# A change to a kernel

A Trainium2 kernel in raw Bass. Each change is traced through the code before it is run; then its result is given, and at the end why.

## The inputs

From the reference program:

~~~python
D_MODEL = 1024
BATCH = 1
SEQ = 256
DEPTH = 2
HEAD_DIM = 64
ATTN_Q_HEADS = 8
ATTN_KV_HEADS = 2
ATTN_GROUP = ATTN_Q_HEADS // ATTN_KV_HEADS
ATTN_WIDTH = ATTN_Q_HEADS * HEAD_DIM
ATTN_KV_WIDTH = ATTN_KV_HEADS * HEAD_DIM
WINDOW = 128
ATTN_BLOCK = 128
RWKV_HEADS = 8
RWKV_WIDTH = RWKV_HEADS * HEAD_DIM
DECAY_LORA = 64
ICLR_LORA = 64
GATE_LORA = 128
RWKV_SIZES = (RWKV_WIDTH, RWKV_WIDTH, RWKV_WIDTH, DECAY_LORA, ICLR_LORA, GATE_LORA)
RWKV_COLS = sum(RWKV_SIZES)
RWKV_LN_EPS = 64e-5
RET_HEADS = 8
RET_WIDTH = RET_HEADS * HEAD_DIM
RET_CHUNK = 128
ROPE_BASE = 10000.0
N_BRANCH = 3
IN_SIZES = (ATTN_WIDTH, ATTN_KV_WIDTH, ATTN_KV_WIDTH, RWKV_COLS,
            RET_WIDTH, RET_WIDTH, RET_WIDTH, RET_WIDTH, N_BRANCH * D_MODEL)
IN_WIDTH = sum(IN_SIZES)
D_FF = -((-8 * D_MODEL) // (3 * 256)) * 256
NORM_EPS = 1e-6
DEPTH_2 = 1
MIX_WIDTH = D_MODEL
MLSTM_WIDTH = MIX_WIDTH // 2
MLSTM_HEADS = 4
MLSTM_HEAD_DIM = MLSTM_WIDTH // MLSTM_HEADS
MLSTM_CHUNK = 128
def setup_inputs(seed=0):
    out = dict(first_inputs(seed))
    for name, value in second_inputs(seed + 1).items():
        if name != "x":
            out[name + "_2"] = value
    return out
def setup_inputs(seed=0):
    import zlib
    import numpy as np
    out = dict(_drawn_inputs(seed))
    spreads = {}
    factors = {'attn_q_norm_g': 8.0,
     'attn_k_norm_g': 8.0,
     'attn_sinks': 29.424,
     'rwkv_w2': 8.0,
     'rwkv_k_k': 7.343,
     'rwkv_k_a': 4.51,
     'rwkv_lnx_g': 4.644,
     'rwkv_lnx_b': 4.991,
     'b_ada_2': 2.696,
     'g_mix_2': 5.49,
     'conv_qk_b_2': 34.292,
     'mlstm_norm_g_2': 8.0,
     'conv_hy_b_2': 3.012,
     'hy_freq_2': 5.851,
     'hyena_norm_g_2': 8.0,
     'g_ffn_2': 5.645,
     'g_final_2': 8.007}
    for name, (base, spread) in spreads.items():
        noise = np.random.default_rng([zlib.crc32(name.encode()), seed]).standard_normal(out[name].shape)
        drawn = base * np.exp(spread * noise) if base else spread * noise
        out[name] = jnp.asarray(drawn.astype(out[name].dtype))
    for name, factor in factors.items():
        out[name] = (out[name] * factor).astype(out[name].dtype)
    return out
~~~

## The kernel

This version passes the check below. Parts that the changes do not touch are left out, as marked.

~~~python
import math
from contextlib import ExitStack
import numpy as np
import concourse.bass as bass
import concourse.mybir as mybir
from concourse.alu_op_type import AluOpType as ALU
F32 = mybir.dt.float32
U32 = mybir.dt.uint32
F32R = mybir.dt.float32r
ACT = mybir.ActivationFunctionType
AX = mybir.AxisListType.X
P = 128
T = 256
TT = T // P
# ... lines 15 to 17 left out
HD = 64
# ... lines 19 to 32 left out
H2, DH2 = 4, 128
EXPERTS, CAP, F_E = 16, 32, 2048
IN2 = 3600
RING, SLOT = 3, 4096
# ... lines 37 to 82 left out
D_CS, D_CI, D_MASK, D_Z, D_SEL, D_IOTA, D_TOK, D_NT = 0, 1024, 2048, 3072, 3328, 3840, 4096, 4098
D_WORK, D_N = 3840, 4100
P2_GMIX, P2_GFFN, P2_GFIN, P2_BIN, P2_BG, P2_CQW, P2_CQB, P2_CHW, P2_CHB, P2_MN, P2_HBIAS, P2_HN, P2_HY = (
# ... lines 86 to 92 left out
def layer_constants():
# ... lines 94 to 98 left out
    half = HD // 2
    same = p // HD == f // HD
    c[:, C_PERM:C_PERM + P] = np.where(same & (p == f + half), -1.0, 0) + np.where(same & (p == f - half), 1.0, 0)
    for kv in range(2):
        c[:, C_DUP + kv * P:C_DUP + (kv + 1) * P] = p == kv * HD + f % HD
    inv = (1.0 / (np.float32(10000.0) ** (np.arange(half, dtype=np.float32) * np.float32(2.0) / HD))).astype(np.float32)
    ang = np.arange(T, dtype=np.float32)[None, :] * inv[:, None]
    c[:, C_COS:C_COS + T] = np.tile(np.cos(ang), (P // half, 1))
    c[:, C_SIN:C_SIN + T] = np.tile(np.sin(ang), (P // half, 1))
# ... lines 108 to 111 left out
    for n, keep in enumerate([p > f, p <= f, p < f, p <= f]):
# ... lines 113 to 123 left out
def second_constants():
# ... lines 125 to 141 left out
    for h in range(H2):
# ... lines 143 to 158 left out
def pack_second(a):
    rows = lambda v: np.concatenate([v, np.zeros((P - v.shape[0],) + v.shape[1:], v.dtype)], axis=0)
    b = a["b_in_2"][0]
    bias = np.concatenate([b[:2048], b[2064:]])
    parts = [columns(a["g_mix_2"][0]), columns(a["g_ffn_2"][0]), columns(a["g_final_2"]), columns(bias),
             rows(b[2048:2064].reshape(4, H2).T),
# ... lines 165 to 168 left out
def build(nc, io):
    ctx = ExitStack()
    with ctx:
# ... lines 172 to 195 left out
        bias = sb("bias", [P, 4])
        PS = ctx.enter_context(nc.psum_tensor("PS", [P, 8, 512], F32))
# ... lines 198 to 209 left out
        def banks(at, n, *dims):
            v = PS[:, at:at + n, :].rearrange("p a b -> p (a b)")
            if dims:
                m = 1
                for d in dims:
                    m *= d
                v = v[:, 0:m]
            if len(dims) == 2:
                v = v.rearrange("p (a b) -> p a b", b=dims[1])
            if len(dims) == 3:
                v = v.rearrange("p (a b c) -> p a b c", b=dims[1], c=dims[2])
            return v
        ident, ones, bd = con[:, C_ID:C_ID + P], con[:, C_ONES:C_ONES + P], con[:, C_BD:C_BD + P]
        perm = con[:, C_PERM:C_PERM + P]
        epsc, lnxc, onec = bias[:, 0:1], bias[:, 1:2], bias[:, 2:3]
# ... lines 225 to 292 left out
            return START + LAYER_BLOCKS * l + q + 1
        def bank(l, q):
            return (LAYER_BLOCKS * l + q) % 2
        def full(l, n):
            return 32 * (LAYER_SLOTS // RING * l + n // RING + 1)
        def every_other(x, lev, odd):
            m = 1 << lev
            if len(x.shape) == 2:
                return x.rearrange("p (a s m) -> p a s m", s=2, m=m)[:, :, odd, :]
            return x.rearrange("p u (a s m) -> p u a s m", s=2, m=m)[:, :, :, odd, :]
        def hrow(h):
            return slice(HD * (h % 2), HD * (h % 2) + HD)
        def matrix(t, h):
            return HEADS * t + HEADS // 2 * (h % 2) + h // 2
        c2 = w_(12288, D_WORK)
        c3 = cond.rearrange("p k n -> p (k n)")[:, 0:D_N - D_WORK]
        p2 = w_(16384, P2_N)
        wrt = lora[:, 256:384].rearrange("p (k e) -> p k e", e=EXPERTS)
        hyw1, hyw2 = lora[0:33, 384:448], lora[0:64, 448:512]
        ARG, TRN = lora[0:64, 512:768], lora[0:64, 768:1024]
        CS, CI = (c2[:, c:c + 1024].rearrange("p (a s n) -> p a s n", s=2, n=T) for c in (D_CS, D_CI))
        MASK2 = c2[:, D_MASK:D_MASK + 1024]
        FILT, KF = w_(0, TT, 4, 512), w_(4096, TT, 2, 2, 512)
        HYW3, DELTA = w_(8192, 2048), w_(10240, 2048)
        YF = w_(10240, TT, 2, 512)
        TMP = w_(8192, 4, 512)
        WIN = proj[:, 56:60, :].rearrange("p a b -> p (a b)").rearrange("p (a b) -> p a b", b=512)
        ZTOK = WIN
        E2, EMS, NUM = w_(0, 2, TT, T), w_(1024, 2, T), w_(1536, 2, T)
        HS2, LF, BB = w_(2048, H2, T), w_(3072, 2, T), w_(3584, 2, T)
        VT2 = proj[:, 48:52, :].rearrange("p a b -> p (a b)").rearrange("p (a b) -> p a b", b=512)
        G4 = proj[:, 52:56, :]
        AA, NM, EMR, ZER = (proj[:, b:b + 2, :] for b in (0, 2, 4, 6))
        ACOL = small[:, 0:16].rearrange("p (d t h) -> p d t h", t=TT, h=H2)
        gs1, gs2 = small[:, 16:24], small[:, 24:32]
        QK2, HX2 = proj[:, 28:36, :], proj[:, 36:48, :]
        tok_high, tok_low = rounded("tok_high", "proj", 0, [TT, D]), rounded("tok_low", "proj", 49 * T, [TT, D])
        XS = proj[:, 8:24, :].rearrange("p e (k s) -> p e k s", s=CAP)
        XSE = proj[:, 24, :].rearrange("p (k s) -> p k s", s=CAP)
        PICK = rounded("pick", "proj", 25 * T, [TT, 512])
        GE = proj[:, 29, :]
        flat = lambda a: proj[:, a:a + 2, :].rearrange("p a b -> p (a b)")
        HSE, HE, HTE, YE = flat(32), flat(34), flat(36), flat(38)
        AFF = proj[0:EXPERTS, 40, :]
        DIAG = flat(42)
        LOG = proj[:, 44, 0:32].rearrange("p (t e) -> p t e", e=EXPERTS)
        VAL, IDXU, IDXF = proj[0:EXPERTS, 45, 0:32], proj[0:EXPERTS, 45, 32:64], proj[0:EXPERTS, 45, 64:96]
        REP = proj[0:EXPERTS, 46, :].rearrange("p (a r s) -> p a r s", r=4, s=CAP)
        IG = proj[:, 47, 0:32].rearrange("p (a e) -> p a e", e=EXPERTS)
        ST4 = proj[:, 47, 32:64]
        ZERO = proj[:, 48, 0:P]
        SQ2, STD2, RSTD2 = proj[:, 48:56, :], proj[:, 40, :], proj[:, 41, :]
        E2F = w_(0, 4, T)
        G_STAT = stat[:, 0:4 * TT]
        more_slots = w_(0, 4, SLOT)
        YE2 = flat(30)
# ... lines 349 to 357 left out
        names2 = """two_loaded f_hid f_arg f_sin f_abs f_win f_h f_filt f_sum kf_ready kf_out
            sq2 ss2 std2 h2_ready act2 dve2 conv_ready conv_act gate_rows ln_rows rows_ready em_rows
            m_tr m_out m_s m_em m_emo m_arg m_exp m_w m_num m_h
            z_tr z_out u2_ready yf_ready yt_ready z_ready2 r_sq r_ss r_std r_rs r_wide cat_ready
# ... lines 362 to 365 left out
        S = {n: again[i - 1] if 0 < i <= len(again) else sem(n) for i, n in enumerate(names2)}
        (two_loaded, f_hid, f_arg, f_sin, f_abs, f_win, f_h, f_filt, f_sum, kf_ready, kf_out,
         sq2, ss2, std2, h2_ready, act2, dve2, conv_ready, conv_act, gate_rows, ln_rows, rows_ready, em_rows,
         m_tr, m_out, m_s, m_em, m_emo, m_arg, m_exp, m_w, m_num, m_h,
         z_tr, z_out, u2_ready, yf_ready, yt_ready, z_ready2, r_sq, r_ss, r_std, r_rs, r_wide, cat_ready,
# ... lines 371 to 383 left out
        def second_sync(sp, load, by_rows):
            for n in range(TWO_SLOTS):
                if n < RING:
                    sp.wait_ge(block_done, BASE2 - (RING - 1 - n))
                elif n < 8:
                    sp.wait_ge(block_done, BASE2 + 2 * (n - RING + 1))
                else:
                    sp.wait_ge(block_done, BASE2 + 12 + 2 * ((n - 8) // 2))
                s = n % RING
                if n < 8:
                    at, cols = IN2_ORDER[n]
                    by_rows(io["w_in_2"][0][:, at:at + cols], s, cols)
                else:
                    s, half = out_place(n - 8), n % 2
                    by_rows(io["w_out_2"][0][:, 256 * (n - 8):256 * (n - 7)], s, 256, ring[:, s, 2048 * half:2048 * (half + 1)])
            def expert_load(e, n, m):
                if n < 8:
                    w = io[("w_gate_2", "w_up_2")[n // 4]][0][e]
                    rows, cols = 2 * P, F_E
                    w = w[rows * (n % 4):rows * (n % 4 + 1), :]
                else:
                    cols = D
                    w = io["w_down_2"][0][e][4 * P * (n - 8):4 * P * (n - 7), :]
                by_rows(w, None, cols, expert_slot(m), place_full(m))
            def expert_half(e, dh, m):
                w = io["w_down_2"][0][e][8 * P:16 * P, 512 * dh:512 * (dh + 1)]
                by_rows(w, None, 512, expert_slot(m), place_full(m))
            for m in range(PAIR * EXPERT_SLOTS):
# ... lines 412 to 418 stand in the diff
                    sp.wait_ge(block_done, BASE2 + 18)
                elif m == 7:
                    sp.wait_ge(block_done, BASE2 + 20)
                elif m >= RING_E:
                    sp.wait_ge(expert_slots, EXPERT_SLOTS + m - RING_E + 1)
                    sp.sem_inc(slot_freed, 1)
                expert_load(m // EXPERT_SLOTS, m % EXPERT_SLOTS, m)
            with sp.Fori(1, EXPERTS // PAIR - 1) as pair:
                for m in range(PAIR * EXPERT_SLOTS):
                    sp.wait_ge(expert_slots, PAIR * EXPERT_SLOTS * pair + EXPERT_SLOTS + m - RING_E + 1)
                    sp.sem_inc(slot_freed, 1)
                    expert_load(PAIR * pair + m // EXPERT_SLOTS, m % EXPERT_SLOTS, m)
            for m in range(PAIR * EXPERT_SLOTS):
                sp.wait_ge(expert_slots, EXPERT_SLOTS * (EXPERTS - PAIR) + EXPERT_SLOTS + m - RING_E + 1)
                sp.sem_inc(slot_freed, 1)
                e, n = EXPERTS - PAIR + m // EXPERT_SLOTS, m % EXPERT_SLOTS
                if e == EXPERTS - 1 and n >= 10:
                    expert_half(e, n - 10, m)
                else:
                    expert_load(e, n, m)
            y = io["yT"].rearrange("(k p) t -> p k t", p=P)
            for half in range(2):
                k = slice(4 * half, 4 * half + 4)
                sp.wait_ge(h2_ready, 2 * KD + 1 + half)
                sp.dma_start(y[:, k, :], hT[:, k, :]).then_inc(out_done, 16)
            sp.wait_ge(out_done, 32)
        def second_pool(pool):
            pool.wait_ge(layer_go, LAYERS)
        def second_tensor(pe):
# ... lines 448 to 455 left out
            def four_columns(bank, src, signal):
                for b in range(4):
                    for t in range(TT):
                        c = TT * b + t
                        mm = nt.matmul(PS[:, bank, c:c + 1], src[:, b, P * t:P * (t + 1)], ones[:, 0:1], start=True, stop=True)
                mm.then_inc(signal, 1)
            def four_rows(bank, n):
                pe.wait_ge(r_rs, n)
                for b in range(4):
                    for t in range(TT):
                        c, at = TT * b + t, T * (b % 2) + P * t
                        mm = nt.transpose(PS[:, bank + b // 2, at:at + P], G_STAT[:, c:c + 1].broadcast_to([P, P]), ident)
                mm.then_inc(r_wide, 1)
# ... lines 469 to 480 left out
            def project(lo, hi, scaled=None):
                for q in range(lo, hi):
                    n, half = q // 2, q % 2
                    s, cols = n % RING, IN2_ORDER[n][1]
                    if half == 0:
                        pe.wait_ge(ring_full[s], FULL2 + 32 * (n // RING + 1))
                    m = cols // 4
                    product(q, lambda b, k: ring[:, s, cols * k + m * (2 * half + b):cols * k + m * (2 * half + b + 1)],
# ... lines 489 to 496 left out
            def filter_spectra(lo, hi):
                for i in range(lo, hi):
                    o, s, kt = i // 4, i // 2 % 2, i % 2
                    if i >= 4:
                        pe.wait_ge(kf_out, i - 3)
                    for t in range(TT):
                        mm = nt.matmul(PS[:, 4 + i % 4, :], CS[:, t, s, P * kt:P * (kt + 1)], FILT[:, t, 2 * o + s, :], start=(t == 0), stop=(t == 1))
# ... lines 504 to 520 left out
            def mlstm():
                pe.wait_ge(act2, 8)
                pe.wait_ge(kf_out, 8)
                for t in range(TT):
                    for b in range(H2):
# ... lines 526 to 529 left out
                for d in range(2):
                    for t in range(TT):
                        at = 4 * (2 * d + t)
                        mm = nt.transpose(PS[:, 5, at:at + 4], AA[0:H2, d, P * t:P * (t + 1)], ident[0:H2, 0:H2])
                mm.then_inc(m_tr, 1)
                pe.wait_ge(em_rows, 1)
                pe.wait_ge(conv_act, 1)
                pe.wait_ge(m_out, 3)
                for h in range(H2):
                    if h:
                        pe.wait_ge(m_h, h)
                    sel = c2[0:H2, D_SEL + P * h:D_SEL + P * (h + 1)]
                    nt.matmul(PS[:, 3, :], sel, NM[0:H2, :, :].rearrange("p a b -> p (a b)"), start=True, stop=True)
                    nt.matmul(PS[:, 4, :], sel, EMR[0:H2, :, :].rearrange("p a b -> p (a b)"), start=True, stop=True).then_inc(m_em, 1)
                    for j in range(TT):
                        mm = nt.matmul(PS[:, 2, T * j:T * (j + 1)], QK2[:, 4 + h, P * j:P * (j + 1)], QK2[:, h, :], start=True, stop=True)
                    mm.then_inc(m_s, 1)
                    project(9 + 2 * h, 10 + 2 * h)
                    pe.wait_ge(m_w, h + 1)
                    for d in range(2):
                        for j in range(TT):
                            nt.matmul(PS[:, 5, T * d:T * (d + 1)], VT2[:, j, P * h:P * (h + 1)], E2[:, d, j, :], start=(j == 0), stop=(j == 1))
                    for d in range(2):
                        for j in range(TT):
                            mm = nt.matmul(PS[:, 6, T * d:T * (d + 1)], ones, E2[:, d, j, :], start=(j == 0), stop=(j == 1))
                    mm.then_inc(m_num, 1)
                    if h < H2 - 1:
# ... lines 557 to 570 stand in the diff
                    for kt in range(TT):
                        if o == 0 and kt == 1:
                            pe.wait_ge(m_h, H2)
                        for s in range(2):
                            for t in range(TT):
                                mm = nt.matmul(PS[:, 2 + 2 * kt + s, :], CS[:, t, s, P * kt:P * (kt + 1)], ZTOK[:, t, :], start=(t == 0), stop=(t == 1))
                        mm.then_inc(u2_ready, 1)
                    if o == 0:
                        pe.wait_ge(r_sq, 1)
                        four_columns(0, E2F, r_ss)
                    for i, (b, n) in enumerate([(b, n) for n in range(4) for b in (0, 2)] + [(b, n) for b in (1, 3) for n in range(4)]):
                        if b == 0 and n % 2 == 0:
                            pe.wait_ge(yf_ready, TT * o + n // 2 + 1)
                        if o == 0 and i == 8:
# ... lines 585 to 591 stand in the diff
                def weight(n, b, k):
                    at = 2048 * (n % 2) + 256 * k + P * b
                    return ring[:, out_place(n), at:at + P]
                def loaded(n):
                    pe.wait_ge(ring_full[out_place(n)], out_full(n))
                def part(q, b, lo, hi):
                    for k in range(lo, hi):
                        mm = nt.matmul(PS[:, q % 2, T * b:T * (b + 1)], weight(q - 16, b, k), hT[:, k, :], start=(k == 0), stop=(k == KD - 1))
                    return mm
                pe.wait_ge(act2, 16)
                pe.wait_ge(cat_ready, 1)
                for q in (16, 17):
                    loaded(q - 16)
                    part(q, 0, 0, 4)
                four_rows(2, 2)
                pe.wait_ge(cat_ready, 2)
                for q in (16, 17):
                    part(q, 0, 4, KD)
                    part(q, 1, 0, KD).then_inc(block_done, 1)
                for n in (2, 3):
                    loaded(n)
                    product(16 + n, lambda b, k: weight(n, b, k), lambda k: hT[:, k, :], KD)
            def route():
                for t in range(TT):
                    for k in range(KD):
# ... lines 617 to 733 left out
                first_expert()
                expert(1, 0, 1)
                with pe.Fori(1, EXPERTS // PAIR - 1) as pair:
                    for par in range(PAIR):
                        expert(PAIR * pair + par, pair, par)
                expert(EXPERTS - 2, EXPERTS // PAIR - 1, 0)
                last_expert()
            norm_sums(1)
            project_beside_filters()
            mlstm()
            hyena()
            out()
            pe.sem_inc(expert_slots, EXPERT_SLOTS)
            norm_sums(2)
            route()
            experts()
        def second_scalar(act):
            na = nc.scalar
            def root(n):
                act.wait_ge(ss2, n)
                na.activation(STD2, PS[:, 2, 0:T], ACT.Sqrt, bias=epsc, scale=1.0 / D).then_inc(std2, 1)
            def shifted(n, shift):
                for k in range(KD):
                    act.wait_ge(h2_scaled, KD * (n - 1) + k + 1)
                    na.activation(hT[:, k, :], hT[:, k, :], ACT.Identity, bias=mod[:, shift + k:shift + k + 1]).then_inc(h2_ready, 1)
            def four_roots(n):
                act.wait_ge(r_ss, n)
                na.activation(G_STAT, PS[:, 2 * (n - 1), 0:4 * TT], ACT.Sqrt, bias=epsc, scale=1.0 / P).then_inc(r_std, 1)
            act.wait_ge(par_loaded, 16 * LAYERS)
            act.wait_ge(lora_loaded, 16 * LAYERS)
            act.dma_start(c2, io["constants_2"][:, 0:D_WORK]).then_inc(two_loaded, 16)
            act.dma_start(c3, io["constants_2"][:, D_WORK:D_N]).then_inc(two_loaded, 16)
            act.dma_start(wrt, io["router"]).then_inc(two_loaded, 16)
            act.dma_start(hyw1, io["hy_w1_2"][0]).then_inc(two_loaded, 16)
            act.dma_start(hyw2, io["hy_w2_2"][0]).then_inc(two_loaded, 16)
            act.dma_start(HYW3[0:64, :], io["hy_w3_2"][0]).then_inc(two_loaded, 16)
            act.dma_start(DELTA, io["hy_deltas_2"].partition_broadcast(P).rearrange("p o n -> p (o n)")).then_inc(two_loaded, 16)
            def proj_out(lo, hi):
                for q in range(lo, hi):
                    act.wait_ge(block_done, BASE2 + q + 1)
                    at = IN2_BLOCKS[q // 2]
                    for b in range(2):
                        if at is None:
                            n = 2 * (q % 2) + b
                            ins = na.activation(G4[0:H2, n, :], PS[0:H2, q % 2, T * b:T * (b + 1)], ACT.Identity,
                                                bias=p2[0:H2, P2_BG + n:P2_BG + n + 1])
                        else:
                            n = at + 2 * (q % 2) + b
                            ins = na.activation(proj[:, n, :], PS[:, q % 2, T * b:T * (b + 1)], ACT.Sigmoid if at == 12 else ACT.Identity,
                                                bias=p2[:, P2_BIN + n:P2_BIN + n + 1])
                    ins.then_inc(act2, 1)
            def filter_windows(lo, hi):
                for i in range(lo, hi):
                    c, t = i // 2, i % 2
                    if i >= 2:
                        act.wait_ge(f_filt, i - 1)
                    na.activation(WIN[:, i % 2, :], DELTA[:, 512 * c:512 * (c + 1)], ACT.Exp, scale=c3[:, D_NT - D_WORK + t:D_NT - D_WORK + t + 1]).then_inc(f_win, 1)
            def filter_spectra(lo, hi):
                for i in range(lo, hi):
                    o, s, kt = i // 4, i // 2 % 2, i % 2
                    act.wait_ge(kf_ready, i + 1)
                    na.activation(KF[:, kt, o, s, :], PS[:, 4 + i % 4, :], ACT.Copy).then_inc(kf_out, 1)
# ... lines 796 to 812 left out
            na.activation(LF[0:H2], LF[0:H2], ACT.Exp, scale=-1.0).then_inc(ln_rows, 1)
            act.wait_ge(ln_rows, 1)
            na.activation(LF[0:H2], LF[0:H2], ACT.Ln, bias=onec[0:H2, :]).then_inc(ln_rows, 1)
# ... lines 816 to 822 left out
            na.activation(EMR[0:H2], EMR[0:H2], ACT.Exp, scale=-1.0).then_inc(em_rows, 1)
            for h in range(H2):
# ... lines 825 to 829 left out
            for o in range(2):
# ... lines 831 to 833 left out
                if o == 0:
                    act.wait_ge(m_h, H2)
                    na.activation(E2F, HS2, ACT.Square).then_inc(r_sq, 1)
# ... lines 837 to 848 left out
            for k in range(KD):
                act.wait_ge(xs_psum, k + 1)
                na.activation(XS[:, :, k, :], banks(4 + k % 4, 1, EXPERTS, CAP), ACT.Copy).then_inc(xs_out, 1)
# ... lines 852 to 859 left out
        def second_vector(dve):
            nv = nc.vector
            count = [0]
            def link(ins):
                count[0] += 1
                ins.then_inc(vec2, 1)
                dve.wait_ge(vec2, count[0])
# ... lines 867 to 876 left out
            def sine_argument(n):
                dve.wait_ge(f_hid, n + 1)
                link(nv.tensor_scalar(ARG, PS[0:64, 3, T * n:T * (n + 1)], p2[0:64, P2_HY + n:P2_HY + n + 1], p2[0:64, P2_HY + 2:P2_HY + 3], ALU.add, ALU.mult))
# ... lines 880 to 904 left out
            def conv(dst, src, w, b, lo, hi, blocks):
                tap = lambda i, j: p2[:, w + blocks * j + i:w + blocks * j + i + 1]
                u = lambda i: proj[:, src + i, :]
                for i in range(lo, hi):
                    ins = nv.tensor_scalar(dst[:, i, :], u(i), tap(i, 1), p2[:, b + i:b + i + 1], ALU.mult, ALU.add)
# ... lines 910 to 921 left out
            def mlstm():
                f = G4[0:H2, 1::2, :]
                i_ = G4[0:H2, 0::2, :]
                lf, bb, aa, nm, emr, zer = (a[0:H2] for a in (LF, BB, AA, NM, EMR, ZER))
# ... lines 926 to 944 left out
                for h in range(H2):
# ... lines 946 to 948 left out
                            ins = nv.tensor_scalar(E2[:, d, j, :], PS[:, 3, T * d:T * (d + 1)], ACOL[:, d, j, h:h + 1], 0.0, ALU.add, ALU.min)
                    ins.then_inc(m_arg, 1)
                    dve.wait_ge(m_exp, h + 1)
                    link(nv.tensor_tensor(e1, e1, MASK2, ALU.mult))
                    dve.wait_ge(m_s, h + 1)
                    e3 = E2.rearrange("p d j t -> p d (j t)")
                    nv.scalar_tensor_tensor(e3, PS[:, 2, :].unsqueeze(1).broadcast_to([P, 2, 512]), DH2 ** -0.5, e3, ALU.mult, ALU.mult)\
                        .then_inc(m_w, 1)
                    lo, hi = max(4 * h - 2, 0), min(4 * h + 2, 12)
                    dve.wait_ge(act2, 8 + hi // 2)
                    conv(HX2, 16, P2_CHW, P2_CHB, lo, hi, 12)
                    if h == H2 - 1:
                        dve.sem_inc(z_conv, 1)
                    dve.wait_ge(m_num, h + 1)
                    dve.wait_ge(m_emo, h + 1)
                    ems = EMS.rearrange("p a b -> p (a b)")
                    num = NUM.rearrange("p a b -> p (a b)")
                    link(nv.scalar_tensor_tensor(num, PS[:, 6, :], -1.0, ems, ALU.mult, ALU.max))
                    link(nv.tensor_tensor(num, PS[:, 6, :], num, ALU.max))
                    link(nv.reciprocal(num, num))
                    link(nv.tensor_tensor(num, PS[:, 5, :], num, ALU.mult))
                    nv.tensor_tensor(HS2[:, h, :], NUM[:, 0, :], NUM[:, 1, :], ALU.add).then_inc(m_h, 1)
            def group_roots(n):
                dve.wait_ge(r_std, n)
                nv.reciprocal(G_STAT, G_STAT).then_inc(r_rs, 1)
            def group_norm(n, x, gain, at, gate):
                dve.wait_ge(r_wide, n)
                wide = banks(2 * (n - 1), 2, 4, T)
                for b in range(4):
                    ins = nv.scalar_tensor_tensor(hT[:, at + b, :], x[:, b, :], p2[:, gain + b:gain + b + 1], wide[:, b, :], ALU.mult, ALU.mult)
                if gate is not None:
                    link(ins)
                    ins = nv.tensor_tensor(hT[:, at:at + 4, :], hT[:, at:at + 4, :], gate, ALU.mult)
                ins.then_inc(cat_ready, 1)
            def hyena():
                z = HX2[:, 8:12, :]
                dve.wait_ge(m_h, H2)
                for o in range(2):
                    for kt in range(TT):
                        dve.wait_ge(u2_ready, TT * o + kt + 1)
                        x, f = PS[:, 2 + 2 * kt:4 + 2 * kt, :], KF[:, kt, o, :, :]
                        for n, (a, b) in enumerate(((0, 0), (1, 1), (0, 1), (1, 0))):
                            ins = nv.tensor_tensor(TMP[:, n, :], x[:, a, :], f[:, b, :], ALU.mult)
                        link(ins)
                        nv.tensor_tensor(YF[:, kt, 0, :], TMP[:, 0, :], TMP[:, 1, :], ALU.subtract)
                        nv.tensor_tensor(YF[:, kt, 1, :], TMP[:, 2, :], TMP[:, 3, :], ALU.add).then_inc(yf_ready, 1)
                        dve.wait_ge(yf_ready, TT * o + kt + 1)
                    if o == 0:
# ... lines 997 to 1010 stand in the diff
                for b in range(2):
                    k = 2 * n + b
                    ins = nv.scalar_tensor_tensor(xT[:, k, :], PS[:, bank, T * b:T * (b + 1)], mod[:, gate + k:gate + k + 1], xT[:, k, :],
                                                  ALU.mult, ALU.add)
                ins.then_inc(signal, 1)
            def low_tokens(lo, hi):
                for i in range(lo, hi):
                    t, c = i // 2, slice(512 * (i % 2), 512 * (i % 2) + 512)
                    dve.wait_ge(tok2_out, i + 1)
                    nv.tensor_tensor(tok_low[:, t, c], PS[:, 4 + i, :], tok_high[:, t, c].bitcast(F32), ALU.subtract).then_inc(tok2_low, 1)
            def route():
                m, s = ST4[:, 0:TT], ST4[:, TT:2 * TT]
                wide = lambda a: a.unsqueeze(2).broadcast_to([P, TT, EXPERTS])
                dve.wait_ge(rt_logit, 1)
                lg = banks(2, 1, TT, EXPERTS)
                link(nv.tensor_reduce(m, lg, AX, ALU.max))
                nv.tensor_tensor(LOG, lg, wide(m), ALU.subtract).then_inc(rt_max, 1)
                low_tokens(0, 2)
                dve.wait_ge(rt_exp, 1)
                link(nv.tensor_reduce(s, LOG, AX, ALU.add))
                link(nv.reciprocal(s, s))
                nv.tensor_tensor(LOG, LOG, wide(s), ALU.mult).then_inc(rt_prob, 1)
                low_tokens(2, 4)
                dve.wait_ge(rt_tr, 1)
# ... lines 1035 to 1041 left out
                for a, src in enumerate((IDXF, VAL)):
# ... lines 1043 to 1056 left out
            def experts():
# ... lines 1058 to 1085 left out
                for n, b in enumerate((6, 7, 0, 1)):
# ... lines 1087 to 1093 left out
            link(nv.scalar_tensor_tensor(gs1, mod[:, 8:16], 1.0, p2[:, P2_GMIX:P2_GMIX + KD], ALU.add, ALU.mult))
            link(nv.scalar_tensor_tensor(gs2, mod[:, 32:40], 1.0, p2[:, P2_GFFN:P2_GFFN + KD], ALU.add, ALU.mult))
# ... lines 1096 to 1108 left out
            for k in range(KD):
                ins = nv.scalar_tensor_tensor(hT[:, k, :], xT[:, k, :], p2[:, P2_GFIN + k:P2_GFIN + k + 1], RSTD2, ALU.mult, ALU.mult)
# ... lines 1111 to 1114 left out
        def _(sp):
            def load(slot, pieces, landed=None):
                for dst, src in pieces:
                    sp.dma_start(dst, src).then_inc(ring_full[slot] if landed is None else landed, 16)
# ... lines 1119 to 1125 left out
            for l in range(LAYERS):
                for n in range(LAYER_SLOTS):
                    if n >= RING:
                        sp.wait_ge(block_done, START + LAYER_BLOCKS * l + SLOT_DONE[n - RING])
                    else:
                        sp.wait_ge(block_done, START + LAYER_BLOCKS * l - (RING - 1 - n))
                    sp.sem_inc(slot_freed, 1)
# ... lines 1133 to 1135 left out
                    elif n < N_PROJ // 2:
                        by_rows(io["w_in"][l][:, IN_ORDER[n]:IN_ORDER[n] + 512], s, 512)
                        if l + n == 0:
                            sp.dma_start(con[:, :], io["constants"]).then_inc(con_loaded, 16)
# ... lines 1140 to 1151 left out
            second_sync(sp, load, by_rows)
        @block.gpsimd
        def _(pool):
            pool.memset(bias[:, 0:1], EPS).then_inc(bias_set, 1)
            pool.memset(bias[:, 1:2], LNX_EPS).then_inc(bias_set, 1)
            pool.memset(bias[:, 2:3], 1.0).then_inc(bias_set, 1)
            for l in range(LAYERS):
# ... lines 1159 to 1167 left out
                for n, at in enumerate((B_RQ, B_RK)):
# ... lines 1169 to 1178 left out
        def _(pe):
# ... lines 1180 to 1271 left out
            def project(l, lo, hi):
                for q in range(lo, hi):
                    s, half = q // 2 % RING, q % 2
                    if half == 0:
                        pe.wait_ge(ring_full[s], full(l, q // 2))
                    product(l, q, lambda b, k: ring[:, s, 512 * k + P * (2 * half + b):512 * k + P * (2 * half + b + 1)],
# ... lines 1278 to 1295 left out
            def head_rows(bank, wide, blocks, signal):
                for b in range(blocks):
                    for t in range(TT):
                        at = T * (b % 2) + P * t
                        mm = nt.transpose(PS[:, bank + b // 2, at:at + P], wide[:, b, P * t:P * (t + 1)], ident)
# ... lines 1301 to 1331 left out
            def rwkv_decayed():
                pe.wait_ge(gram_in, 1)
                for n, src in enumerate((AT, KK)):
# ... lines 1335 to 1358 left out
            def rwkv_grams(t):
# ... lines 1360 to 1367 left out
                for h in range(HEADS):
                    bk = 2 + h % 2 + 2 * (h // 2 % 2)
# ... lines 1370 to 1372 left out
                    nt.matmul(PS[:, bk, 0:P], AT[o, b, cols], AR[o, b, t, 1, :], start=True, stop=True)
                    nt.matmul(PS[:, bk, P:3 * P], KK[o, b, cols], AR[o, b, t, :, :].rearrange("p a b -> p (a b)"),
                              start=True, stop=True).then_inc(gram_ready, 1)
            def rwkv_levels(l):
# ... lines 1377 to 1379 left out
                for lev in range(BASE_LEVEL, LEVELS):
                    last = lev == LEVELS - 1
                    for pair in range(0, GROUPS, 2):
# ... lines 1383 to 1390 left out
                        for g in (pair, pair + 1):
# ... lines 1392 to 1395 left out
                            for i in range(4):
                                bk, c = 2 + 2 * (g % 2) + i // 2, 2 * P * (i % 2)
                                w, q = W1S[:, 4 * (g % 2) + i, :], Q1[:, 4 * g + i, :]
                                mm = nt.matmul(every_other(PS[:, bk, c:c + P], lev, 1), q, every_other(w, lev, 1), start=True, stop=True)
                                if not last:
                                    mm = nt.matmul(every_other(PS[:, bk, c + P:c + 2 * P], lev, 0), w, every_other(q, lev, 0),
# ... lines 1402 to 1447 left out
            def attention(l):
# ... lines 1449 to 1466 left out
                for r, (t, heads) in enumerate(ROUNDS):
# ... lines 1468 to 1470 left out
                    for n, h in enumerate(heads):
# ... lines 1472 to 1482 left out
                    for n, h in enumerate(heads):
# ... lines 1484 to 1488 left out
            def rwkv_norm_and_retention(l):
                def scores(lo, hi):
                    for i in range(lo, hi):
                        h = SCORE_HEADS[i]
                        o, b, bk = hrow(h), h // 2, 2 + h % 2 + 2 * (h // 2 % 2)
                        if i >= 4:
                            pe.wait_ge(rs_out, i - 3)
                        nt.matmul(PS[:, bk, 0:T], proj[o, B_RK + b, 0:P], proj[o, B_RQ + b, :], start=True, stop=True)
                        nt.matmul(PS[:, bk, T:T + P], proj[o, B_RK + b, P:T], proj[o, B_RQ + b, P:T], start=True, stop=True)\
# ... lines 1498 to 1516 left out
                for h in range(HEADS):
# ... lines 1518 to 1520 left out
                    bk, c = 2 + b // 2, T * (b % 2)
                    nt.matmul(PS[o, bk, c:c + T], VRET[:, 0, HD * h:HD * (h + 1)], SM[:, h, 0:T], start=True, stop=False)
                    mm = nt.matmul(PS[o, bk, c + P:c + T], VRET[:, 1, HD * h:HD * (h + 1)], SM[:, h, T:T + P], start=False, stop=True)
# ... lines 1524 to 1622 left out
        def _(act):
# ... lines 1624 to 1642 left out
            def norm_root(m):
                act.wait_ge(ss_ready, m + 1)
                na.activation(STD, PS[:, 2, 0:T], ACT.Sqrt, bias=epsc, scale=1.0 / D).then_inc(std_ready, 1)
# ... lines 1646 to 1649 left out
            def lora_outputs():
                for n, (dst, col) in enumerate(((X1, PL_W0), (AT, PL_A0))):
                    act.wait_ge(lora_done, n + 1)
                    for b in range(HB):
                        na.activation(dst[:, b, :], PS[:, 2 + 2 * n + b // 2, T * (b % 2):T * (b % 2 + 1)], ACT.Sigmoid,
                                      bias=par[:, col + b:col + b + 1]).then_inc(lora_out, 1)
# ... lines 1656 to 1658 left out
            def rwkv_prep():
                act.wait_ge(kk_ss, 1)
                na.activation(KK_STAT, PS[:, 2, 0:4 * HB], ACT.Sqrt).then_inc(kk_std, 1)
# ... lines 1662 to 1664 left out
            def rwkv_exponentials():
                act.wait_ge(cum_ready, 2)
                na.activation(X1[:, :, :], X1[:, :, :], ACT.Exp, scale=-KAPPA).then_inc(exps_ready, 1)
                na.activation(X3[:, :, :], X2[:, :, :], ACT.Exp, scale=-KAPPA).then_inc(exps_ready, 1)
                act.wait_ge(exps_ready, 2)
                na.activation(X2[:, :, :], X2[:, :, :], ACT.Exp, scale=KAPPA).then_inc(exps_ready, 1)
                na.activation(MIDE, MID[:, :, 1], ACT.Exp, scale=-KAPPA).then_inc(exps_ready, 1)
# ... lines 1672 to 1680 left out
            def rwkv_chunk(t):
# ... lines 1682 to 1684 left out
                for odd in range(2):
                    na.activation(RHS[:, odd::2, :], banks(6 + odd, 1, HB, HD), ACT.Copy).then_inc(rhs_out, 1)
# ... lines 1687 to 1689 left out
                na.activation(Y[:, :, P * t:P * (t + 1)], banks(3, 1, HB, P), ACT.Copy).then_inc(y_out, 1)
            def rwkv_norm():
# ... lines 1692 to 1695 left out
                na.activation(LN_STAT, PS[:, 6, 0:4 * HB], ACT.Sqrt, bias=lnxc, scale=1.0 / HD).then_inc(ln_std, 1)
            def attention(l):
                act.wait_ge(att_ss, 1)
                na.activation(ATT_STAT, PS[:, 2, 0:4 * (HB + 1)], ACT.Sqrt, bias=epsc, scale=1.0 / HD).then_inc(att_std, 1)
# ... lines 1700 to 1704 left out
                for r, (t, heads) in enumerate(ROUNDS):
# ... lines 1706 to 1710 left out
                    na.activation(PT[:, :, :].rearrange("p a b -> p (a b)"), banks(6, 2), ACT.Copy).then_inc(pt_out, 1)
# ... lines 1712 to 1716 left out
            def retention():
                act.wait_ge(oc_psum, 1)
                na.activation(proj[:, B_RQ:B_RQ + HB, :].rearrange("p a b -> p (a b)"), banks(2, 2), ACT.Copy).then_inc(oc_out, 1)
                act.wait_ge(oc_ss, 1)
                na.activation(OC_STAT, PS[:, 2, 0:4 * HB], ACT.Sqrt, bias=epsc, scale=1.0 / HD).then_inc(oc_std, 1)
# ... lines 1722 to 1742 left out
            act.dma_start(p2, io["params_2"]).then_inc(two_loaded, 16)
            act.wait_ge(bias_set, 3)
            na.activation(bias[:, 3:4], bias[:, 2:3], ACT.Copy)
# ... lines 1746 to 1793 left out
        def _(dve):
            nv = nc.vector
            count = [0]
            def link(ins):
                count[0] += 1
                ins.then_inc(vec_order, 1)
                dve.wait_ge(vec_order, count[0])
# ... lines 1801 to 1805 left out
            def widened(wide, stat):
                c = stat.shape[1]
                w = wide.rearrange("p b t -> p (b t)").rearrange("p (c n) -> p c n", n=HD)
# ... lines 1809 to 1836 left out
            def scaled_tile(l, q):
                dve.wait_ge(block_done, done(l, q))
                nv.tensor_tensor(proj[:, 2 * q:2 * q + 2, :], banks(bank(l, q), 1, 2, T), rstd_wide, ALU.mult).then_inc(dve_taken, 1)
# ... lines 1840 to 1852 left out
            def rwkv_prep(l):
# ... lines 1854 to 1878 left out
                link(nv.tensor_tensor(KK, banks(2, 2, HB, T), KK, ALU.mult))
# ... lines 1880 to 1894 left out
            def rwkv_triangles(t):
# ... lines 1896 to 1898 left out
                for n in range(2):
                    nv.copy_predicated(LM[:, HEADS * t + 4 * n:HEADS * t + 4 * n + 4, :], mask, banks(4 + 2 * t + n, 1, 4, P)).then_inc(l_taken, 1)
# ... lines 1901 to 1946 left out
            def rwkv_levels(l):
                ada_rows(l, 0)
                for lev in range(BASE_LEVEL, LEVELS):
                    at = C_LVL + P * (lev - BASE_LEVEL)
                    lm = con[:, at:at + P].unsqueeze(1).broadcast_to([P, 4, P])
                    for pair in range(0, GROUPS, 2):
                        for g in (pair, pair + 1):
                            dve.wait_ge(w1_ready, GROUPS * (lev - BASE_LEVEL) + g + 1)
                            nv.tensor_tensor(W1S[:, 4 * (g % 2):4 * (g % 2) + 4, :], banks(6 + g % 2, 1, 4, P), lm, ALU.mult).then_inc(w1_masked, 1)
                        ada_rows(l, (lev - BASE_LEVEL) * 2 + pair // 2 + 1)
                        for g in (pair, pair + 1):
                            dve.wait_ge(dq_ready, GROUPS * (lev - BASE_LEVEL) + g + 1)
                            add = banks(2 + 2 * (g % 2), 2, 4, 2 * P)
                            for side, q in enumerate((Q0, Q1) if lev < LEVELS - 1 else (Q0,)):
# ... lines 1961 to 1981 left out
            def attention(l):
# ... lines 1983 to 1988 left out
                nv.tensor_tensor(r, banks(2, 2, HB, T), v, ALU.mult).then_inc(bonus_out, 1)
# ... lines 1990 to 2004 left out
                nv.scalar_tensor_tensor(q, q, par[:, PL_QN:PL_QN + 1], banks(2, 2, HB, T), ALU.mult, ALU.mult).then_inc(att_qk, 1)
# ... lines 2006 to 2008 left out
                for rnd, (t, heads) in enumerate(ROUNDS):
                    n, w = len(heads), P * (t + 1)
                    s = SCO.rearrange("p (a b) -> p a b", b=w)
                    wide = lambda a: a[:, 0:n].unsqueeze(2).broadcast_to([P, n, w])
# ... lines 2013 to 2018 left out
                    link(nv.scalar_tensor_tensor(s, banks(2, 2, n, w), HD ** -0.5, mask.unsqueeze(1).broadcast_to([P, n, w]), ALU.mult, ALU.add))
                    link(nv.tensor_reduce(MX[:, 0:n], s, AX, ALU.max))
                    link(nv.tensor_tensor(MM[:, 0:n], MX[:, 0:n], sink, ALU.max))
                    link(nv.tensor_tensor(s, s, wide(MM), ALU.subtract))
# ... lines 2023 to 2029 left out
                    nv.tensor_tensor(s, s, wide(SUM), ALU.mult).then_inc(p_ready, 1)
# ... lines 2031 to 2034 left out
            def rotation(l, n):
# ... lines 2036 to 2039 left out
                link(nv.tensor_tensor(ROT, banks(4, 2, HB, T), sin, ALU.mult))
                dve.wait_ge(pool_made, n + 1)
                nv.tensor_tensor(x, x, ROT, ALU.add).then_inc(rot_out, 1)
            def rwkv_norm_and_retention(l):
# ... lines 2044 to 2052 left out
                link(nv.scalar_tensor_tensor(Y, banks(6, 2, HB, T), -1.0 / HD, Y, ALU.mult, ALU.add))
# ... lines 2054 to 2062 left out
                link(nv.tensor_tensor(Y, banks(6, 2, HB, T), Y, ALU.mult))
# ... lines 2064 to 2075 left out
                nv.tensor_tensor(o, GATED, banks(2, 2, HB, T), ALU.mult).then_inc(oc_ready, 1)
                mix(l, 1, 3, 4)
                low_weights(l, S_OUT)
            def mix(l, br, lo, hi):
                for i in range(lo, hi):
# ... lines 2081 to 2084 left out
                    ps = banks(bank(l, q), 1, 2, T)
# ... lines 2086 to 2100 left out
            def residual(l, q0, n, blocks, next_slots, m, gain):
                for i in range(n):
                    dve.wait_ge(block_done, done(l, q0 + i))
                    x = xT[:, blocks * i:blocks * (i + 1), :]
                    nv.tensor_tensor(x, x, banks(bank(l, q0 + i), 1, blocks, T), ALU.add).then_inc(dve_taken, 1)
# ... lines 2106 to 2115 left out
            def ffn(l):
                for n in range(N_FFN // 2):
# ... lines 2118 to 2120 left out
                    if n == 0:
                        nv.tensor_tensor(x, banks(bank(l, Q_FFN + 1), 1, 2, T), rstd_wide, ALU.mult).then_inc(dve_taken, 1)
# ... lines 2123 to 2125 left out
                    else:
                        dve.wait_ge(act_taken, taken_at(l, Q_FFN + 2 * n))
                        nv.tensor_tensor(x, banks(bank(l, Q_FFN + 1), 1, 2, T), silu, ALU.mult).then_inc(dve_taken, 1)
# ... lines 2129 to 2151 left out
            for l in range(LAYERS):
# ... lines 2153 to 2180 left out
                nv.tensor_tensor(SILU[:, 0, :].rearrange("p (a b) -> p a b", b=T), banks(bank(l, Q_FFN), 1, 2, T), rstd_wide, ALU.mult)\
# ... lines 2182 to 2222 left out
~~~

## The check

Each version is built for the chip and then run in the instruction-level simulator with its race detector on. The run must end, and the outputs must be finite and agree with the reference within bounds. A version can fail by a data race, a semaphore race, a deadlock, NaN or inf, wrong values, a read of memory that it has not written, or a refusal by the build. The simulator fills memory that was never written with NaN and refuses most reads of bytes that still belong to an earlier tile.

## Change 1, to the kernel above

~~~diff
--- before.py
+++ after.py
@@ -412,7 +412,7 @@
                 if m == 1:
                     sp.wait_ge(block_done, BASE2 + 16)
                 elif m == 2:
-                    sp.wait_ge(yt_ready, 2)
+                    sp.wait_ge(yt_ready, 4)
                 elif m == 5:
                     sp.wait_ge(r_ss, 2)
                 elif m == 6:
@@ -557,14 +557,14 @@
                         project(10 + 2 * h, 11 + 2 * h)
             def hyena():
                 for o in range(2):
-                    if o:
-                        pe.wait_ge(z_ready2, 1)
-                    else:
+                    if o == 0:
                         pe.wait_ge(z_conv, 1)
                         pe.wait_ge(act2, 15)
-                    for t in range(TT):
-                        bk = 6 + t if o else (7, 0)[t]
-                        for b in range(4):
+                    for i, b in enumerate((0, 2, 1, 3)):
+                        if o and i % 2 == 0:
+                            pe.wait_ge(z_ready2, i // 2 + 1)
+                        for t in range(TT):
+                            bk = 6 + t if o else (7, 0)[t]
                             mm = nt.transpose(PS[:, bk, P * b:P * (b + 1)], HX2[:, 8 + b, P * t:P * (t + 1)], ident)
                     mm.then_inc(z_tr, 1)
                     pe.wait_ge(z_out, 2 * (o + 1))
@@ -585,7 +585,8 @@
                             four_rows(0, 1)
                         mm = nt.matmul(PS[:, 6 + b // 2, T * (b % 2):T * (b % 2 + 1)], YF[:, n // 2, n % 2, P * b:P * (b + 1)],
                                        CI[:, n // 2, n % 2, :], start=(n == 0), stop=(n == 3))
-                    mm.then_inc(yt_ready, 1)
+                        if i % 8 == 7:
+                            mm.then_inc(yt_ready, 1)
                 pe.wait_ge(r_sq, 2)
                 four_columns(2, E2F, r_ss)
             def out():
@@ -997,14 +998,19 @@
                         group_roots(1)
                         dve.wait_ge(act2, 16)
                         group_norm(1, HS2, P2_MN, 0, proj[:, 12:16, :])
-                    dve.wait_ge(yt_ready, o + 1)
-                    for b in range(4):
-                        ins = nv.scalar_tensor_tensor(z[:, b, :], z[:, b, :], p2[:, P2_HBIAS + 4 * o + b:P2_HBIAS + 4 * o + b + 1],
-                                                      PS[:, 6 + b // 2, T * (b % 2):T * (b % 2 + 1)], ALU.mult, ALU.add)
-                    link(ins)
-                    nv.tensor_tensor(z, z, HX2[:, 4 * o:4 * o + 4, :], ALU.mult).then_inc(z_ready2, 1)
-                    dve.wait_ge(z_ready2, o + 1)
-                nv.tensor_tensor(E2F, z, z, ALU.mult).then_inc(r_sq, 1)
+                    for half in range(2):
+                        dve.wait_ge(yt_ready, 2 * o + half + 1)
+                        for b in (half, half + 2):
+                            ins = nv.scalar_tensor_tensor(z[:, b, :], z[:, b, :], p2[:, P2_HBIAS + 4 * o + b:P2_HBIAS + 4 * o + b + 1],
+                                                          PS[:, 6 + b // 2, T * (b % 2):T * (b % 2 + 1)], ALU.mult, ALU.add)
+                        link(ins)
+                        zh = z[:, half::2, :]
+                        nv.tensor_tensor(zh, zh, HX2[:, 4 * o + half:4 * o + 4:2, :], ALU.mult).then_inc(z_ready2, 1)
+                        dve.wait_ge(z_ready2, 2 * o + half + 1)
+                        if o:
+                            ins = nv.tensor_tensor(E2F[:, half::2, :], zh, zh, ALU.mult)
+                            if half:
+                                ins.then_inc(r_sq, 1)
                 group_roots(2)
                 group_norm(2, z, P2_HN, 4, None)
             def residual(n, signal, gate, bank):
~~~

### Trace

**Step 1. Hunks.**
- Sync: the load of expert slot m == 2 now waits `yt_ready` for 4 instead of 2.
- Tensor engine, start of `hyena`: the `z_ready2` wait moves inside the block loop. The order is b = 0, 2, 1, 3, with waits for 1 and 2 when o = 1. The targets are still banks 7, 0 (o = 0) and 6, 7 (o = 1).
- Tensor engine, inverse product: `yt_ready` rises at i = 7 and i = 15, so twice per order. Banks 6 and 7.
- Vector engine: the one step over four blocks becomes two halves, (0, 2) then (1, 3). Each waits on `yt_ready`, reads banks 6 and 7, writes `z` (HX2 8..11) and raises `z_ready2`. `E2F` is written by halves when o = 1, with `r_sq` on the second.

**Step 2. Counts of `yt_ready`.** Per order, i runs 0..15. `if i % 8 == 7` fires at 7 and 15, giving values 1, 2 for o = 0 and 3, 4 for o = 1. The vector waits `2 * o + half + 1` are 1, 2, 3, 4. Sync waits for 4, the last product, as its 2 was before. Nothing in these numbers can leave a printed wait unmet.

**Step 3. Counts of `z_ready2`.** The vector engine raises it once per half: 1, 2 in o = 0, then 3, 4. Its own waits `2 * o + half + 1` match. The tensor engine waits only when o = 1: i = 0 gives 1 and i = 2 gives 2. `z_tr` still rises once per order, on the last transpose. The order of waits has no cycle: the transposes of o = 1 follow all products of o = 0 on the tensor queue, and those need nothing from z of the new order. Any other user of either semaphore would be in left-out lines.

**Step 4. Do the first-half products cover blocks 0 and 2?** The list begins (0,0), (2,0), (0,1), (2,1), (0,2), (2,2), (0,3), (2,3), which are i = 0..7. Then (1,0)..(1,3) are i = 8..11 and (3,0)..(3,3) are i = 12..15. At i = 7 both blocks 0 and 2 have had n = 3. Matmuls complete in program order, so the increment at i = 7 covers both sums. The values themselves are complete.

**Step 5. Which banks does each side touch after that first increment?** The product writes `PS[:, 6 + b // 2, T * (b % 2):T * (b % 2 + 1)]`:
- b = 0: bank 6, columns 0..255.
- b = 2: bank 7, columns 0..255.
- b = 1: bank 6, columns 256..511.
- b = 3: bank 7, columns 256..511.

The vector engine, released by `yt_ready` ≥ 1 (or 3), reads bank 6 columns 0..255 and then bank 7 columns 0..255. Meanwhile the tensor engine goes on to i = 8..15, writing the other half of the same two banks on all 128 partitions. Is there something between them? The removed `dve.wait_ge(yt_ready, o + 1)` came after i = 15. The new one does not. For o = 0, `four_rows(0, 1)` stands before i = 8 and waits `r_rs` ≥ 1, which orders that point after the vector engine's `group_roots(1)`. But the first-half reads come later still, after `group_norm(1, ...)`. Nothing makes products 8..15 wait for those reads, nor the reads wait for those products. For o = 1, i = 8 has no such stop at all.

The Trainium skill's page on PSUM says two engines on one bank and one 32-partition quadrant at the same time collide even at disjoint columns, and that the guard must be by bank. That makes this an unordered write and read of banks 6 and 7.

**Step 6. Is there also a conflict in the same bytes?** Take the start of o = 1. The tensor engine passes `pe.wait_ge(z_ready2, 1)` once the vector engine finishes half 0 of o = 0. It then transposes b = 0 and b = 2 into `PS[:, bk, P * b:P * (b + 1)]` with bk = 6 and 7:
- b = 0 writes columns 0..127.
- b = 2 writes columns 256..383.

The vector engine's half 1 of o = 0 reads `PS[:, 6, 256:512]` for b = 1 and `PS[:, 7, 256:512]` for b = 3, after `yt_ready` ≥ 2. Does `z_ready2` ≥ 1 imply those reads are finished? No: half 1 comes after that increment in the vector program. The wait for 2 stands only before b = 1. So the transpose of block 2 may replace columns 256..383 of bank 6 or 7 before the vector engine has read the sums there. The old code waited for the single increment that followed all four reads. This is an overlap of real bytes, and if the transpose won, z would be wrong.

**Step 7. SBUF sides of the early transposes.** They read HX2 8 and 10 while half 1 writes HX2 9 and 11, so these are disjoint. In o = 0 the blocks are all ready through `z_conv` and `act2` ≥ 15, so the changed order alone does nothing there. Banks 7 and 0 are used as before.

**Step 8. New operands.** `z[:, half::2, :]` picks 0, 2 or 1, 3. `HX2[:, 4 * o + half:4 * o + 4:2, :]` picks 0, 2 / 1, 3 for o = 0 and 4, 6 / 5, 7 for o = 1. Shapes are [128, 2, 256] on both sides, in SBUF float32, a plain strided pattern. Each fused step has just one tensor from PSUM. All of this is legal.

**Step 9. Vector dependences.** `link(ins)` waits for the second fused step, and the first goes before it on a strict FIFO queue. The multiply raises `z_ready2`, and the engine waits for its value before the square. The `E2F` square of half 0 has no increment of its own, but the second square follows on the same queue and carries `r_sq`. The earlier use of `E2F` by `four_columns(0, E2F, r_ss)` precedes the o = 1 products on the tensor queue, so the first square, after `yt_ready` ≥ 3, is ordered behind it. These places hold.

**Step 10. Weighing.** The counts fit and the run should not hang. Two faults remain, both unordered accesses to banks 6 and 7. First met is the o = 0 half-0 read against products 8..15. Next is the o = 1 transpose of block 2 against the half-1 read, which overlaps in bytes. A race detector that follows semaphores should report either one whatever the timing, before outputs are compared. Even a detector that works by bytes and not banks has the second. The forecast is a data race.

Verdict before the run: it fails with a data race (chance of passing: 4 in 100).

### Result

The version failed with a data race.

~~~text
PsumBankConflict: PSUM bank conflict (core 0): DVE READ(PS) and the earlier PE WRITE(PS) both use PSUM bank 6, partitions 0-31, and nothing orders them: the earlier instruction is PE instruction #7162 and engine DVE is only synchronized with PE instructions through #7158.
Prior Instruction I-8799 :  PE Matmult out=[dt.float32@PS_set+3328:[[4096, 128], [1, 256]]] in=[dt.float32@work_set+14080:[[16640, 128], [1, 256]], dt.float32@work_set+11904:[[16640, 128], [1, 128]]] start_tensor_calc=False stop_tensor_calc=True tile_size=(128, 128) tile_position=(0, 0) 
Current Instruction I-12489 : DVE TensorScalarPtr wait:S[y_ready]>=1 out=[dt.float32@proj_set+11264:[[15360, 128], [1, 256]]] in=[dt.float32@proj_set+11264:[[15360, 128], [1, 256]], dt.float32@work_set+16524:[[16640, 128], [1, 1]], dt.float32@PS_set+3072:[[4096, 128], [1, 256]]] op0=AluOpType.mult reverse0=False op1=AluOpType.add reverse1=False apply_transpose=False is_tensor_scalar_addr=False is_scalar_tensor_tensor=True is_tensor_tensor_scan=False negate_second_output=False 
~~~

## Trying a fix

Step 5: with `y_ready` >= 1, DVE I-12489 reads bank 6 at 3072 (b = 0). PE #7162 writes 3328 (b = 1, n = 3); DVE is ordered only through #7158. Each half needs its own bank, and step 6's transposes must avoid the bank still being read.

~~~diff
--- before.py
+++ after.py
@@ -561,9 +561,9 @@
                         pe.wait_ge(z_conv, 1)
                         pe.wait_ge(act2, 15)
-                    for i, b in enumerate((0, 2, 1, 3)):
-                        if o and i % 2 == 0:
-                            pe.wait_ge(z_ready2, i // 2 + 1)
-                        for t in range(TT):
-                            bk = 6 + t if o else (7, 0)[t]
+                    for t in range(TT):
+                        bk = 6 + t if o else (7, 0)[t]
+                        for b in range(4):
+                            if o and t == 0 and b % 2 == 0:
+                                pe.wait_ge(z_ready2, b // 2 + 1)
                             mm = nt.transpose(PS[:, bk, P * b:P * (b + 1)], HX2[:, 8 + b, P * t:P * (t + 1)], ident)
                     mm.then_inc(z_tr, 1)
@@ -579,5 +579,5 @@
                         pe.wait_ge(r_sq, 1)
                         four_columns(0, E2F, r_ss)
-                    for i, (b, n) in enumerate([(b, n) for n in range(4) for b in (0, 2)] + [(b, n) for b in (1, 3) for n in range(4)]):
+                    for i, (b, n) in enumerate([(b, n) for b in range(4) for n in range(4)]):
                         if b == 0 and n % 2 == 0:
                             pe.wait_ge(yf_ready, TT * o + n // 2 + 1)
@@ -1001,13 +1001,13 @@
                     for half in range(2):
                         dve.wait_ge(yt_ready, 2 * o + half + 1)
-                        for b in (half, half + 2):
+                        for b in (2 * half, 2 * half + 1):
                             ins = nv.scalar_tensor_tensor(z[:, b, :], z[:, b, :], p2[:, P2_HBIAS + 4 * o + b:P2_HBIAS + 4 * o + b + 1],
                                                           PS[:, 6 + b // 2, T * (b % 2):T * (b % 2 + 1)], ALU.mult, ALU.add)
                         link(ins)
-                        zh = z[:, half::2, :]
-                        nv.tensor_tensor(zh, zh, HX2[:, 4 * o + half:4 * o + 4:2, :], ALU.mult).then_inc(z_ready2, 1)
+                        zh = z[:, 2 * half:2 * half + 2, :]
+                        nv.tensor_tensor(zh, zh, HX2[:, 4 * o + 2 * half:4 * o + 2 * half + 2, :], ALU.mult).then_inc(z_ready2, 1)
                         dve.wait_ge(z_ready2, 2 * o + half + 1)
                         if o:
-                            ins = nv.tensor_tensor(E2F[:, half::2, :], zh, zh, ALU.mult)
+                            ins = nv.tensor_tensor(E2F[:, 2 * half:2 * half + 2, :], zh, zh, ALU.mult)
                             if half:
                                 ins.then_inc(r_sq, 1)
~~~

Half 0 now owns bank 6 and half 1 bank 7. At o = 1 only transposes of blocks 0 and 1 into bank 6 precede `z_ready2` >= 2; all bank 7 transposes follow it. Block sums run one after another, so no `start` breaks an open sum. The counts stay 1 to 4, and both `yf_ready` waits remain before `four_rows`. A left-out user of `yt_ready` or `z_ready2` is the main risk, and likely absent. Chance of passing: 88 in 100.

The patched version passed the check.

The patched version passed, so bank 6 for half 0 and bank 7 for half 1 satisfies the check; it was not run on a chip. The patch cures the fault. It gives up part of the early work: two transposes instead of four before `z_ready2` reaches 2, and two products instead of four before the second `yf_ready` wait of an order. That left-out lines hold no other user of the two semaphores was a guess.

## Why change 1 failed

The rule is in the message and on the Trainium skill's PSUM page: two engines in one bank and quadrant must be ordered, even at disjoint columns. In the passing kernel `yt_ready` rose only after i = 15, and `z_ready2` only after all four reads. By that page, where the accesses meet on a chip, they raise a collision error and the read mostly returns wrong data. How often they would meet was not measured.

The trace in hindsight. Step 5 decided it, and it holds. Step 6's second fault is also real in the code, and the message does not reach it. The patched version lacks it: half 1 reads bank 7 alone, and at o = 1 every transpose into bank 7 follows the wait for `z_ready2` at 2. The failing run settles which of the two comes first, and that the checker works by bank and partitions, which Step 10 had left open.

To carry over. When one completion signal over a set of PSUM results is split so that a reader starts earlier, list the banks of the results still being written and of the writes the reader's own early signal releases. Disjoint columns of a shared bank are not enough where both sides touch the same quadrant.
